# Score accumulation order in the masked attention, and the PSUM pool of the compressed-branch transposes, in a two-layer DSA/SWA/NSA block

A Trainium2 kernel in Tile, reviewed for correctness before it was run.

## The reference

~~~python
import jax, jax.numpy as jnp
from jax import lax
import numpy as np
D_MODEL = 1024
BATCH = 1
SEQ = 256
DEPTH = 2
HEAD_DIM = 64
N_Q_HEADS = 8
N_KV_HEADS = 2
MIX_WIDTH = N_Q_HEADS * HEAD_DIM
KV_WIDTH = N_KV_HEADS * HEAD_DIM
N_MIXERS = 3
D_FF = 4 * D_MODEL
ROPE_THETA = 10000.0
EPS = 1e-6
NEG_INF = -1e30
Q_BLOCK = 128
IDX_HEADS = 4
IDX_DIM = 64
DSA_TOPK_MAX = 256
SWA_WINDOW = 128
CMP_LEN = 32
CMP_STRIDE = 16
CMP_HIDDEN = 256
SLC_LEN = 64
SLC_TOPN = 16
SLC_Q_BLOCK = 64
NSA_WINDOW = 512
FORCE_SCORE = 1e9
IN_SIZES = (
    MIX_WIDTH, KV_WIDTH, KV_WIDTH, IDX_HEADS * IDX_DIM, IDX_DIM, IDX_HEADS,
    MIX_WIDTH, KV_WIDTH, KV_WIDTH,
    MIX_WIDTH, KV_WIDTH, KV_WIDTH, KV_WIDTH, KV_WIDTH, KV_WIDTH, KV_WIDTH, 3 * N_Q_HEADS,
    N_MIXERS * D_MODEL,
)
D_IN = sum(IN_SIZES)
IN_OFFSETS = tuple(int(o) for o in np.cumsum(IN_SIZES)[:-1])
kernel_name = "hybrid_dsa_swa_nsa_block"
def rms_norm(x, g):
    xf = x.astype(jnp.float32)
    y = xf * lax.rsqrt(jnp.mean(xf * xf, axis=-1, keepdims=True) + EPS)
    return (y * g.astype(jnp.float32)).astype(x.dtype)
def rope_tables(seq_len, dim):
    inv_freq = ROPE_THETA ** (-jnp.arange(0, dim, 2, dtype=jnp.float32) / dim)
    ang = jnp.arange(seq_len, dtype=jnp.float32)[:, None] * inv_freq[None, :]
    return jnp.cos(ang), jnp.sin(ang)
def apply_rope(x, cos, sin):
    c = cos[None, :, None, :].astype(x.dtype)
    s = sin[None, :, None, :].astype(x.dtype)
    x1, x2 = jnp.split(x, 2, axis=-1)
    return jnp.concatenate([x1 * c - x2 * s, x2 * c + x1 * s], axis=-1)
def masked_softmax(s, mask):
    p = jax.nn.softmax(jnp.where(mask, s.astype(jnp.float32), NEG_INF), axis=-1)
    return p * mask.astype(jnp.float32)
def to_blocks(t, n_blocks):
    return jnp.swapaxes(t.reshape(t.shape[0], n_blocks, -1, *t.shape[2:]), 0, 1)
def from_blocks(t):
    t = jnp.swapaxes(t, 0, 1)
    return t.reshape(t.shape[0], -1, *t.shape[3:])
def banded_attention(q, k, v, window, sinks):
    B, T, H, D = q.shape
    Hkv = k.shape[2]
    G = H // Hkv
    nb = T // Q_BLOCK
    n_prev = (window + Q_BLOCK - 2) // Q_BLOCK
    pad = n_prev * Q_BLOCK
    width = pad + Q_BLOCK
    kp = jnp.pad(k, ((0, 0), (pad, 0), (0, 0), (0, 0)))
    vp = jnp.pad(v, ((0, 0), (pad, 0), (0, 0), (0, 0)))
    def band(t):
        return jnp.concatenate(
            [t[:, j * Q_BLOCK: j * Q_BLOCK + T].reshape(B, nb, Q_BLOCK, Hkv, D) for j in range(n_prev + 1)], axis=2)
    kb, vb = band(kp), band(vp)
    qb = q.reshape(B, nb, Q_BLOCK, Hkv, G, D)
    r = jnp.arange(Q_BLOCK)[:, None]
    c = jnp.arange(width)[None, :]
    rel = r + pad - c
    kpos = jnp.arange(nb)[:, None, None] * Q_BLOCK - pad + c[None]
    mask = (rel >= 0)[None] & (rel < window)[None] & (kpos >= 0)
    s = jnp.einsum('bnqhgd,bnchd->bnhgqc', qb, kb).astype(jnp.float32) * (D ** -0.5)
    s = jnp.where(mask[None, :, None, None], s, NEG_INF)
    if sinks is not None:
        sink = jnp.broadcast_to(sinks.astype(jnp.float32).reshape(1, 1, Hkv, G, 1, 1), s.shape[:-1] + (1,))
        p = jax.nn.softmax(jnp.concatenate([s, sink], axis=-1), axis=-1)[..., :-1]
    else:
        p = jax.nn.softmax(s, axis=-1)
    o = jnp.einsum('bnhgqc,bnchd->bnqhgd', p.astype(v.dtype), vb)
    return o.reshape(B, T, H, D)
def dsa_attention(q, k, v, iq, ik, iw):
    B, T, H, D = q.shape
    Hkv = k.shape[2]
    G = H // Hkv
    k_top = min(DSA_TOPK_MAX, T // 4)
    nb = T // Q_BLOCK
    kpos = jnp.arange(T)
    gather = jax.vmap(lambda table, idx: table[idx])
    def one_block(inp):
        i, qb, iqb, iwb = inp
        qpos = i * Q_BLOCK + jnp.arange(Q_BLOCK)
        rel = jax.nn.relu(jnp.einsum('bqhd,bsd->bqhs', iqb, ik).astype(jnp.float32) * (IDX_DIM ** -0.5))
        score = jnp.einsum('bqh,bqhs->bqs', iwb.astype(jnp.float32), rel)
        score = jnp.where((kpos[None, :] <= qpos[:, None])[None], score, NEG_INF)
        _, idx = lax.top_k(score, k_top)
        kg, vg = gather(k, idx), gather(v, idx)
        s = jnp.einsum('bqhgd,bqkhd->bqhgk', qb.reshape(B, Q_BLOCK, Hkv, G, D), kg).astype(jnp.float32) * (D ** -0.5)
        p = masked_softmax(s, (idx <= qpos[None, :, None])[:, :, None, None, :])
        o = jnp.einsum('bqhgk,bqkhd->bqhgd', p.astype(v.dtype), vg)
        return o.reshape(B, Q_BLOCK, H, D)
    out = lax.map(one_block, (jnp.arange(nb), to_blocks(q, nb), to_blocks(iq, nb), to_blocks(iw, nb)))
    return from_blocks(out)
def nsa_attention(q, kc, vc, ks, vs, kw, vw, gates, pe_k, pe_v, w_ck1, w_ck2, w_cv1, w_cv2):
    B, T, H, D = q.shape
    Hkv = kc.shape[2]
    G = H // Hkv
    scale = D ** -0.5
    tpos = jnp.arange(T)
    qg = q.reshape(B, T, Hkv, G, D)
    n_cmp = (T - CMP_LEN) // CMP_STRIDE + 1
    cstart = jnp.arange(n_cmp) * CMP_STRIDE
    win = cstart[:, None] + jnp.arange(CMP_LEN)[None, :]
    def compress(t, pe, w1, w2):
        blk = t[:, win] + pe[None, None, :, None, :]
        blk = jnp.swapaxes(blk, 2, 3).reshape(B, n_cmp, Hkv, CMP_LEN * D)
        return jax.nn.relu(blk @ w1) @ w2
    k_cmp = compress(kc, pe_k, w_ck1, w_ck2)
    v_cmp = compress(vc, pe_v, w_cv1, w_cv2)
    cmask = (cstart + CMP_LEN - 1)[None, :] <= tpos[:, None]
    s_cmp = jnp.einsum('bthgd,bchd->bthgc', qg, k_cmp).astype(jnp.float32) * scale
    p_cmp = masked_softmax(s_cmp, cmask[None, :, None, None, :])
    o_cmp = jnp.einsum('bthgc,bchd->bthgd', p_cmp.astype(vc.dtype), v_cmp)
    n_sel = T // SLC_LEN
    n_top = min(SLC_TOPN, n_sel)
    sstart = jnp.arange(n_sel) * SLC_LEN
    overlap = ((cstart[:, None] < sstart[None, :] + SLC_LEN)
               & (cstart[:, None] + CMP_LEN > sstart[None, :])).astype(jnp.float32)
    imp = jnp.einsum('bthgc,cj->bthj', p_cmp, overlap)
    cur = (tpos // SLC_LEN)[:, None]
    jb = jnp.arange(n_sel)[None, :]
    forced = (jb == 0) | (jb == cur) | (jb == cur - 1)
    imp = jnp.where(forced[None, :, None, :], FORCE_SCORE, imp)
    imp = jnp.where((sstart[None, :] <= tpos[:, None])[None, :, None, :], imp, NEG_INF)
    _, sel = lax.top_k(imp, n_top)
    ks_blk = jnp.moveaxis(ks.reshape(B, n_sel, SLC_LEN, Hkv, D), 3, 1)
    vs_blk = jnp.moveaxis(vs.reshape(B, n_sel, SLC_LEN, Hkv, D), 3, 1)
    gather = jax.vmap(jax.vmap(lambda table, idx: table[idx]))
    n_qb = T // SLC_Q_BLOCK
    n_keys = n_top * SLC_LEN
    def one_block(inp):
        i, qb, selb = inp
        qpos = i * SLC_Q_BLOCK + jnp.arange(SLC_Q_BLOCK)
        st = jnp.swapaxes(selb, 1, 2)
        kg = gather(ks_blk, st).reshape(B, Hkv, SLC_Q_BLOCK, n_keys, D)
        vg = gather(vs_blk, st).reshape(B, Hkv, SLC_Q_BLOCK, n_keys, D)
        kpos = (st[..., None] * SLC_LEN + jnp.arange(SLC_LEN)).reshape(B, Hkv, SLC_Q_BLOCK, n_keys)
        valid = jnp.swapaxes(kpos <= qpos[None, None, :, None], 1, 2)
        s = jnp.einsum('bqhgd,bhqkd->bqhgk', qb, kg).astype(jnp.float32) * scale
        p = masked_softmax(s, valid[:, :, :, None, :])
        return jnp.einsum('bqhgk,bhqkd->bqhgd', p.astype(vs.dtype), vg)
    o_slc = from_blocks(lax.map(one_block, (jnp.arange(n_qb), to_blocks(qg, n_qb), to_blocks(sel, n_qb))))
    o_win = banded_attention(q, kw, vw, NSA_WINDOW, None)
    g = jax.nn.sigmoid(gates.reshape(B, T, H, 3))
    return (g[..., 0:1] * o_cmp.reshape(B, T, H, D)
            + g[..., 1:2] * o_slc.reshape(B, T, H, D)
            + g[..., 2:3] * o_win)
def setup_inputs(seed: int = 0) -> dict:
    key = jax.random.key(seed)
    ks = jax.random.split(key, 18)
    def nrm(k, shape, scale):
        return jax.random.normal(k, shape, jnp.float32) * scale
    return {
        "x": nrm(ks[0], (BATCH, SEQ, D_MODEL), 1.0),
        "norm_mix": 1.0 + nrm(ks[1], (DEPTH, D_MODEL), 0.1),
        "w_in": nrm(ks[2], (DEPTH, D_MODEL, D_IN), D_MODEL ** -0.5),
        "q_norm": 1.0 + nrm(ks[3], (DEPTH, N_MIXERS, HEAD_DIM), 0.1),
        "k_norm": 1.0 + nrm(ks[4], (DEPTH, N_MIXERS, HEAD_DIM), 0.1),
        "sinks": nrm(ks[5], (DEPTH, N_Q_HEADS), 1.0),
        "cmp_pe_k": nrm(ks[6], (DEPTH, CMP_LEN, HEAD_DIM), 0.1),
        "cmp_pe_v": nrm(ks[7], (DEPTH, CMP_LEN, HEAD_DIM), 0.1),
        "w_ck1": nrm(ks[8], (DEPTH, CMP_LEN * HEAD_DIM, CMP_HIDDEN), (CMP_LEN * HEAD_DIM) ** -0.5),
        "w_ck2": nrm(ks[9], (DEPTH, CMP_HIDDEN, HEAD_DIM), (CMP_HIDDEN / 2) ** -0.5),
        "w_cv1": nrm(ks[10], (DEPTH, CMP_LEN * HEAD_DIM, CMP_HIDDEN), (CMP_LEN * HEAD_DIM) ** -0.5),
        "w_cv2": nrm(ks[11], (DEPTH, CMP_HIDDEN, HEAD_DIM), (CMP_HIDDEN / 2) ** -0.5),
        "w_branch": nrm(ks[12], (DEPTH, N_MIXERS, MIX_WIDTH, D_MODEL), MIX_WIDTH ** -0.5),
        "w_out": nrm(ks[13], (DEPTH, D_MODEL, D_MODEL), D_MODEL ** -0.5),
        "norm_mlp": 1.0 + nrm(ks[14], (DEPTH, D_MODEL), 0.1),
        "w_up": nrm(ks[15], (DEPTH, D_MODEL, D_FF), D_MODEL ** -0.5),
        "w_down": nrm(ks[16], (DEPTH, D_FF, D_MODEL), D_FF ** -0.5),
    }
def reference(x, norm_mix, w_in, q_norm, k_norm, sinks, cmp_pe_k, cmp_pe_v,
              w_ck1, w_ck2, w_cv1, w_cv2, w_branch, w_out, norm_mlp, w_up, w_down):
    B, T, _ = x.shape
    cos, sin = rope_tables(T, HEAD_DIM)
    def heads(t, n):
        return t.reshape(B, T, n, -1)
    def qk(t, n, gain):
        return apply_rope(rms_norm(heads(t, n), gain), cos, sin)
    for l in range(DEPTH):
        h = rms_norm(x, norm_mix[l])
        z = h @ w_in[l]
        (qa, ka, va, iq, ik, iw, qb, kb, vb,
         qc, kc, vc, ksl, vsl, kwn, vwn, gc, gm) = jnp.split(z, IN_OFFSETS, axis=-1)
        o_a = dsa_attention(qk(qa, N_Q_HEADS, q_norm[l, 0]), qk(ka, N_KV_HEADS, k_norm[l, 0]),
                            heads(va, N_KV_HEADS),
                            apply_rope(heads(iq, IDX_HEADS), cos, sin),
                            apply_rope(heads(ik, 1), cos, sin)[:, :, 0],
                            iw * (IDX_HEADS ** -0.5))
        o_b = banded_attention(qk(qb, N_Q_HEADS, q_norm[l, 1]), qk(kb, N_KV_HEADS, k_norm[l, 1]),
                               heads(vb, N_KV_HEADS), SWA_WINDOW, sinks[l])
        kn = k_norm[l, 2]
        o_c = nsa_attention(qk(qc, N_Q_HEADS, q_norm[l, 2]),
                            qk(kc, N_KV_HEADS, kn), heads(vc, N_KV_HEADS),
                            qk(ksl, N_KV_HEADS, kn), heads(vsl, N_KV_HEADS),
                            qk(kwn, N_KV_HEADS, kn), heads(vwn, N_KV_HEADS),
                            gc, cmp_pe_k[l], cmp_pe_v[l], w_ck1[l], w_ck2[l], w_cv1[l], w_cv2[l])
        o_all = jnp.stack([o_a, o_b, o_c], axis=2).reshape(B, T, N_MIXERS, MIX_WIDTH)
        y = jnp.einsum('btnc,ncd->btnd', o_all, w_branch[l])
        g = jax.nn.sigmoid(gm.reshape(B, T, N_MIXERS, D_MODEL))
        x = x + jnp.sum(g * y, axis=2) @ w_out[l]
        h2 = rms_norm(x, norm_mlp[l])
        x = x + jnp.square(jax.nn.relu(h2 @ w_up[l])) @ w_down[l]
    return x
_drawn_inputs = setup_inputs
def setup_inputs(seed=0):
    import zlib
    import numpy as np
    out = dict(_drawn_inputs(seed))
    spreads = {}
    factors = {'sinks': 4.487, 'cmp_pe_k': 6.368, 'q_norm': 2.691}
    for name, (base, spread) in spreads.items():
        noise = np.random.default_rng([zlib.crc32(name.encode()), seed]).standard_normal(out[name].shape)
        drawn = base * np.exp(spread * noise) if base else spread * noise
        out[name] = __import__('jax').numpy.asarray(drawn.astype(out[name].dtype))
    for name, factor in factors.items():
        out[name] = (out[name] * factor).astype(out[name].dtype)
    return out
~~~

## The kernel before

This version deadlocked:

~~~text
DeadlockException: Deadlock detected!
Tile tabkc_1320_5761 (needed by I-5762, InstTensorTensor from kernel.py::227) is waiting for a slot of tag 'tabkc' of pool 'lay' (bufs=1); all of that tag's slots are held by tabkc_20_241.
Tile o_438_1817 (needed by I-1820, InstMatmult from kernel.py::465) is waiting for a slot of tag 'o' of pool 'ps_o' (bufs=1); all of that tag's slots are held by o_430_1790.
Tile m_450_1856 (needed by I-1857, InstActivation from kernel.py::236) is waiting for a slot of tag 'm' of pool 'mp' (bufs=3); all of that tag's slots are held by m_439_1818, m_444_1832, m_448_1849.
Tile s_602_2453 (needed by I-2454, InstMatmult from kernel.py::555) is waiting for a slot of tag 's' of pool 'ps_s' (bufs=2); all of that tag's slots are held by s_501_2063, s_584_2371.
Tile pr_503_2072 (needed by I-2074, InstActivation from kernel.py::394) is waiting for a slot of tag 'pr' of pool 'pp' (bufs=2); all of that tag's slots are held by pr_459_1889, pr_477_1972.
Tile wh_532_2183 (needed by I-2185, InstTensorCopy from kernel.py::159) is waiting for a slot of tag 'wh' of pool 'wsp' (bufs=5); all of that tag's slots are held by wh_520_2139, wh_522_2147, wh_525_2157, wh_527_2165, wh_530_2175.
Tile raw_551_2257 (needed by I-2258, InstDMACopy from kernel.py::153) is waiting for a slot of tag 'raw' of pool 'wraw' (bufs=3); all of that tag's slots are held by raw_529_2173, raw_534_2191, raw_546_2239.
[cut]
~~~

~~~python
from contextlib import ExitStack
import numpy as np
import concourse.bass as bass
import concourse.tile as tile
from concourse import mybir
from concourse._compat import with_exitstack
F32 = mybir.dt.float32
F32R = mybir.dt.float32r
BF16 = mybir.dt.bfloat16
AF = mybir.ActivationFunctionType
ALU = mybir.AluOpType
AX = mybir.AxisListType
PSUM = bass.MemoryType.PSUM
P = 128
T = 256
NT = 2
D = 1024
KC = D // P
HD = 64
DFF = 4096
DEPTH = 2
EPS = 1e-6
NEG = -1e30
GONE = -3e38
ACT_SET = "exp_and_others"
O_QA, O_KA, O_VA, O_IQ, O_IK, O_IW = 0, 512, 640, 768, 1024, 1088
O_QB, O_KB, O_VB = 1092, 1604, 1732
O_QC, O_KC, O_VC, O_KS, O_VS, O_KW, O_VW = 1860, 2372, 2500, 2628, 2756, 2884, 3012
O_GC, O_GM = 3140, 3164
C_ID = 0
C_M1 = C_ID + P
C_SW = C_M1 + T
C_CM = C_SW + T
C_CV = C_CM + 32
C_BM = C_CV + 32
C_CB = C_BM + 8
C_SB = C_CB + P
C_STK = C_SB + P
C_STV = C_STK + 32
C_N = C_STV + P
def shape_constants():
    c = np.zeros((P, C_N), np.float32)
    r = np.arange(P)
    c[:, C_ID:C_ID + P] = np.eye(P, dtype=np.float32)
    later = (r[None, :] > r[:, None]).astype(np.float32)
    c[:, C_M1 + P:C_M1 + T] = later
    c[:, C_SW:C_SW + P] = (r[None, :] <= r[:, None]).astype(np.float32)
    c[:, C_SW + P:C_SW + T] = later
    for t in range(NT):
        for b in range(16):
            out = ((16 * b + 31 > t * P + r) | (b == 15)).astype(np.float32)
            c[:, C_CM + t * 16 + b] = out
            c[:, C_CV + t * 16 + b] = 1.0 - out
    for h in range(8):
        c[:, C_BM + h] = (r // 16 == h).astype(np.float32)
    inv = np.float32(10000.0) ** (-np.arange(0, HD, 2, dtype=np.float32) / np.float32(HD))
    for t in range(NT):
        ang = (t * P + r).astype(np.float32)[:, None] * inv[None, :].astype(np.float32)
        co, si = np.cos(ang).astype(np.float32), np.sin(ang).astype(np.float32)
        c[:, C_CB + t * HD:C_CB + (t + 1) * HD] = np.concatenate([co, co], 1)
        c[:, C_SB + t * HD:C_SB + (t + 1) * HD] = np.concatenate([-si, si], 1)
    for i in range(64):
        c[i, C_STK + i % 32] = 1.0
        for h in range(8):
            if (i % 32) // 16 == h // 4:
                c[i, C_STV + h * 16 + i % 16] = 1.0
    return c
@with_exitstack
def trunk(ctx: ExitStack, tc: tile.TileContext, A: dict, out: bass.AP):
    nc = tc.nc
    pe, dve, act, pool, sp = nc.tensor, nc.vector, nc.scalar, nc.gpsimd, nc.sync
    def mk(name, bufs=1, space=None):
        kw = {} if space is None else {"space": space}
        return ctx.enter_context(tc.tile_pool(name=name, bufs=bufs, **kw))
    cp = mk("cp")
    lay = mk("lay")
    wraw, wsp = mk("wraw", 3), mk("wsp", 5)
    zp, mp, t4p = mk("zp", 3), mk("mp", 3), mk("t4p", 3)
    hlp, khp = mk("hlp", 1), mk("khp", 2)
    qtp, vtp = mk("qtp", 2), mk("vtp")
    gmp, pp, ptp, otp = mk("gmp", 3), mk("pp", 2), mk("ptp", 2), mk("otp", 2)
    st, sm = mk("st", 2), mk("sm", 3)
    ps_lin = mk("ps_lin", 4, PSUM)
    ps_s = mk("ps_s", 2, PSUM)
    ps_t = mk("ps_t", 1, PSUM)
    ps_o = mk("ps_o", 1, PSUM)
    uid = [0]
    def til(pool_, shape, dt, tag):
        uid[0] += 1
        return pool_.tile(shape, dt, tag=tag, name=f"{tag}_{uid[0]}")
    def bank(pool_, tag, dt=F32):
        return til(pool_, [P, 512], dt, tag)
    ident = cp.tile([P, P], F32, name="ident")
    act.dma_start(out=ident, in_=A["consts"][:, C_ID:C_ID + P])
    xs = []
    for t in range(NT):
        x_t = cp.tile([P, D], F32, name=f"x{t}")
        xs.append(x_t)
    for hf in range(2):
        for t in range(NT):
            sp.dma_start(out=xs[t][:, hf * 512:(hf + 1) * 512], in_=A["x"][0, t * P:(t + 1) * P, hf * 512:(hf + 1) * 512])
    rows = cp.tile([96, P], F32, name="rows")
    for i, key in enumerate(("norm_mix", "norm_mlp")):
        act.dma_start(out=rows[i * 16:(i + 1) * 16, :], in_=A[key].rearrange("l (k p) -> (l k) p", p=P))
    for i, key in enumerate(("cmp_pe_k", "cmp_pe_v")):
        act.dma_start(out=rows[32 + i * 32:64 + i * 32, :], in_=A[key].rearrange("l (a b) d -> (l a) (b d)", b=2))
    con = cp.tile([P, C_N - P], F32, name="con")
    act.dma_start(out=con, in_=A["consts"][:, P:])
    def cst(c0, n):
        return con[:, c0 - P:c0 - P + n]
    qn = cp.tile([P, DEPTH, 3, HD], F32, name="qn")
    kn = cp.tile([P, DEPTH, 3, HD], F32, name="kn")
    for dst, src in ((qn, "q_norm"), (kn, "k_norm")):
        act.dma_start(
            out=dst.rearrange("p l m d -> p (l m d)"),
            in_=A[src].rearrange("l m d -> (l m d)")[None, :].to_broadcast([P, DEPTH * 3 * HD]),
        )
    sink = cp.tile([P, DEPTH * 8], F32, name="sink")
    act.dma_start(out=sink, in_=A["sinks"].rearrange("l h -> (l h)")[None, :].to_broadcast([P, DEPTH * 8]))
    act.preload_act_table_set(ACT_SET)
    rows_ps = bank(ps_o, "o")
    pe.transpose(rows_ps[:, :96], rows, ident[:96, :96])
    cols = cp.tile([P, 96], F32, name="cols")
    dve.tensor_copy(cols, rows_ps[:, :96])
    gcol = cols[:, 0:32].rearrange("p (i l k) -> p i l k", i=2, l=DEPTH)
    pe_t = cols[:, 32:96].rearrange("p (i l a) -> p i l a", i=2, l=DEPTH)
    windows = [cp.tile([P, 8, 66], F32R, name=f"windows{i}") for i in range(2)]
    for w in windows:
        pool.memset(w.bitcast(F32), 0.0)
    nhalf = cp.tile([P, 8], F32, name="nhalf")
    pool.memset(nhalf, -0.5)
    identr = cp.tile([P, P], F32R, name="identr")
    dve.tensor_copy(identr, ident)
    neg_i = cp.tile([P, P], BF16, name="neg_i")
    dve.tensor_scalar(out=neg_i, in0=ident, scalar1=NEG, scalar2=None, op0=ALU.mult)
    m1f = cst(C_M1, T)
    masks = cp.tile([P, 2 * T + 32], BF16, name="masks")
    pool.tensor_copy(masks, cst(C_M1, 2 * T + 32))
    mk_later, mk_sw = masks[:, P:T], masks[:, T:2 * T]
    cb = cst(C_CB, P).rearrange("p (t d) -> p t d", t=NT)
    sb = cst(C_SB, P).rearrange("p (t d) -> p t d", t=NT)
    nsink = cp.tile([P, DEPTH * 8], F32, name="nsink")
    pool.tensor_scalar(out=nsink, in0=sink, scalar1=-1.0, scalar2=None, op0=ALU.mult)
    pool.tensor_scalar(out=kn, in0=kn, scalar1=8.0, scalar2=None, op0=ALU.mult)
    nmask = cp.tile([P, T], F32, name="nmask")
    pool.tensor_scalar(out=nmask, in0=m1f, scalar1=NEG, scalar2=None, op0=ALU.mult)
    def split_psum(hi, lo, src):
        act.copy(hi, src)
        dve.tensor_tensor(out=lo, in0=src, in1=hi.bitcast(F32), op=ALU.subtract)
    def wload(src, kk, n):
        raw = til(wraw, [P, 1024], F32, "raw")
        v = raw[:, :kk * n].rearrange("p (k n) -> p k n", k=kk)
        sp.dma_start(out=v, in_=src)
        return v
    def wsplit(raw2d):
        n = raw2d.shape[-1]
        wh = til(wsp, [P, 512], F32R, "wh")
        wl = til(wsp, [P, 512], F32R, "wl")
        act.copy(wh[:, :n], raw2d)
        dve.tensor_tensor(out=wl[:, :n], in0=raw2d, in1=wh[:, :n].bitcast(F32), op=ALU.subtract)
        return wh[:, :n], wl[:, :n]
    def mm3(ps, ah, al, bh, bl, first, last):
        pe.matmul(ps, lhsT=ah, rhs=bh, start=first, stop=False)
        pe.matmul(ps, lhsT=ah, rhs=bl, start=False, stop=False)
        pe.matmul(ps, lhsT=al, rhs=bh, start=False, stop=last)
    def linear(ps, xh, xl, w, c0, n):
        kc = w.shape[0] // P
        src = w[:, c0:c0 + n].rearrange("(a k p) n -> a p k n", p=P, k=2)
        for a in range(kc // 2):
            raw = wload(src[a], 2, n)
            for j in range(2):
                wh, wl = wsplit(raw[:, j, :])
                k = 2 * a + j
                for t in range(NT):
                    tk = slice(t * P, (t + 1) * P)
                    mm3(ps[t][:, :n], xh[:, k, tk], xl[:, k, tk], wh, wl, k == 0, k == kc - 1)
            yield
    def two_banks():
        return [bank(ps_lin, "lin") for _ in range(NT)]
    def transposed_half(src, t, hf, hi, lo, gain=None):
        ps = bank(ps_s, "s")
        for c in range(4):
            k = hf * 4 + c
            pe.transpose(ps[:, c * P:(c + 1) * P], src[:, k * P:(k + 1) * P], ident)
        tk = slice(t * P, (t + 1) * P)
        if gain is None:
            split_psum(hi[:, hf * 4:hf * 4 + 4, tk], lo[:, hf * 4:hf * 4 + 4, tk], ps.rearrange("p (c q) -> p c q", c=4))
            return
        for c in range(4):
            k = hf * 4 + c
            v = ps[:, c * P:(c + 1) * P]
            act.activation(hi[:, k, tk], v, AF.Copy, scale=gain[:, k:k + 1])
            dve.scalar_tensor_tensor(
                out=lo[:, k, tk], in0=v, scalar=gain[:, k:k + 1], in1=hi[:, k, tk].bitcast(F32),
                op0=ALU.mult, op1=ALU.subtract,
            )
    def x_pair():
        return til(lay, [P, KC, T], F32R, "xTh"), til(lay, [P, KC, T], F32R, "xTl")
    def sum_sq(t):
        junk = til(t4p, [P, D], BF16, "t4")
        ss = til(sm, [P, 1], F32, f"ss{t}")
        act.activation(junk, xs[t], AF.Square, accum_out=ss)
        return ss
    xh, xl = x_pair()
    for hf in range(2):
        for t in range(NT):
            transposed_half(xs[t], t, hf, xh, xl, gcol[:, 0, 0])
    for l in range(DEPTH):
        w_in = A["w_in"][l]
        rstd, hrstd = [], []
        for t in range(NT):
            ss = sum_sq(t)
            v = til(sm, [P, 1], F32, f"ms{t}")
            pool.tensor_scalar(out=v, in0=ss, scalar1=1.0 / D, scalar2=EPS, op0=ALU.mult, op1=ALU.add)
            r = til(lay, [P, 2], F32, f"rstd{t}")
            pool.tensor_tensor(out=r[:, 0:1], in0=v, in1=nhalf[:, 0:1], op=ALU.pow)
            pool.tensor_scalar(out=r[:, 1:2], in0=r[:, 0:1], scalar1=0.5, scalar2=None, op0=ALU.mult)
            rstd.append(r[:, 0:1])
            hrstd.append(r[:, 1:2])
        tabs = {}
        for key, g in (("q", qn), ("k", kn)):
            gs = til(zp, [P, 512], F32, "z")[:, :3 * HD].rearrange("p (m d) -> p m d", m=3)
            pool.tensor_copy(gs[:, :, 0:32], g[:, l, :, 32:64])
            pool.tensor_copy(gs[:, :, 32:64], g[:, l, :, 0:32])
            for kind, base, gg in (("c", cb, g[:, l]), ("s", sb, gs)):
                tb = til(lay, [P, 3, NT, HD], F32, f"tab{key}{kind}")
                pool.tensor_tensor(
                    out=tb,
                    in0=base[:, None].to_broadcast([P, 3, NT, HD]),
                    in1=gg[:, :, None, :].to_broadcast([P, 3, NT, HD]),
                    op=ALU.mult,
                )
                tabs[key + kind] = tb
        def inv_rms(z, h):
            sq = til(mp, [P, 512], F32, "m")[:, :h * HD]
            act.activation(sq, z, AF.Square)
            ss = til(sm, [P, 8], F32, "qss")[:, :h]
            dve.tensor_reduce(out=ss, in_=sq.rearrange("p (h d) -> p h d", h=h), axis=AX.X, op=ALU.add)
            pool.tensor_scalar(out=ss, in0=ss, scalar1=HD * EPS, scalar2=None, op0=ALU.add)
            return ss
        def rope(z, h, ct, s_t):
            y = til(mp, [P, 512], F32, "m")[:, :h * HD]
            w = til(mp, [P, 512], F32, "m")[:, :h * HD]
            z4 = z.rearrange("p (h a d) -> p h a d", h=h, a=2)
            pool.tensor_tensor(
                out=w.rearrange("p (h a d) -> p h a d", h=h, a=2),
                in0=z4[:, :, ::-1, :],
                in1=s_t.rearrange("p (a d) -> p a d", a=2)[:, None].to_broadcast([P, h, 2, 32]),
                op=ALU.mult,
            )
            dve.tensor_tensor(
                out=y.rearrange("p (h d) -> p h d", h=h), in0=z.rearrange("p (h d) -> p h d", h=h),
                in1=ct[:, None, :].to_broadcast([P, h, HD]), op=ALU.mult,
            )
            dve.tensor_tensor(out=y, in0=y, in1=w, op=ALU.add)
            return y
        def q_stack(y, h, dst, t):
            hl = til(hlp, [P, 8, P], F32R, "qhl")
            y3 = y.rearrange("p (h d) -> p h d", h=h)
            act.copy(hl[:, :h, 0:HD], y3)
            dve.tensor_tensor(out=hl[:, :h, HD:P], in0=y3, in1=hl[:, :h, 0:HD].bitcast(F32), op=ALU.subtract)
            for b in range(h // 4):
                ps = bank(ps_t, "t", F32R)
                for i in range(4):
                    pe.transpose(ps[:, i * P:(i + 1) * P], hl[:, b * 4 + i, :], identr)
                act.copy(
                    dst[:, b * 4:b * 4 + 4, t * P:(t + 1) * P],
                    ps.bitcast(F32).rearrange("p (h q) -> p h q", h=4),
                )
        def k_stack(y, h, dst, t):
            hl = til(khp, [P, 2, 192], F32R, "khl")
            y3 = y.rearrange("p (h d) -> p h d", h=h)
            act.copy(hl[:, :h, 0:HD], y3)
            dve.tensor_tensor(out=hl[:, :h, HD:P], in0=y3, in1=hl[:, :h, 0:HD].bitcast(F32), op=ALU.subtract)
            act.copy(hl[:, :h, P:192], hl[:, :h, 0:HD].bitcast(F32))
            ps = bank(ps_t, "t", F32R)
            for i in range(2):
                for g in range(h):
                    pe.transpose(ps[:, (i * h + g) * P:(i * h + g + 1) * P], hl[:, g, i * HD:i * HD + P], identr)
            act.copy(
                dst[:, :, :, t * P:(t + 1) * P],
                ps[:, :2 * h * P].bitcast(F32).rearrange("p (i h q) -> p i h q", i=2, h=h),
            )
        iqT = til(vtp, [P, 4, T], F32R, "iqT")
        ikT = til(vtp, [P, 2, 1, T], F32R, "ikT")
        iw = []
        def indexer():
            ps = two_banks()
            yield from linear(ps, xh, xl, w_in, O_IQ, 324)
            for t in range(NT):
                z = til(zp, [P, 512], F32, "z")[:, :320]
                act.activation(z, ps[t][:, :320], AF.Copy, scale=rstd[t])
                w = til(lay, [P, 4], F32, f"iw{t}")
                dve.tensor_scalar(out=w, in0=ps[t][:, 320:324], scalar1=rstd[t], scalar2=0.0625, op0=ALU.mult, op1=ALU.mult)
                iw.append(w)
                y = rope(z, 5, cb[:, t], sb[:, t])
                q_stack(y[:, :256], 4, iqT, t)
                k_stack(y[:, 256:320], 1, ikT, t)
                yield
        class Mixer:
            pass
        def queries(m, c0, i):
            m.qT = til(qtp, [P, 8, T], F32R, "qT")
            m.rq = [til(lay, [P, 8], F32, f"rq{i}{t}") for t in range(NT)]
            ps = two_banks()
            yield from linear(ps, xh, xl, w_in, c0, 512)
            for t in range(NT):
                z = til(zp, [P, 512], F32, "z")
                act.activation(z, ps[t], AF.Copy, scale=rstd[t])
                y = rope(z, 8, tabs["qc"][:, i, t], tabs["qs"][:, i, t])
                ss = inv_rms(z, 8)
                pool.tensor_tensor(out=m.rq[t], in0=ss, in1=nhalf, op=ALU.pow)
                q_stack(y, 8, m.qT, t)
                yield
        def key_rows(src, t, i, n):
            h = 2 * n
            z = til(zp, [P, 512], F32, "z")[:, :h * HD]
            act.activation(z.rearrange("p (n d) -> p n d", n=n), src, AF.Copy, scale=rstd[t])
            ss = inv_rms(z, h)
            r = til(sm, [P, 8], F32, "rk")[:, :h]
            pool.tensor_tensor(out=r, in0=ss, in1=nhalf[:, :h], op=ALU.pow)
            y = rope(z, h, tabs["kc"][:, i, t], tabs["ks"][:, i, t])
            y3 = y.rearrange("p (h d) -> p h d", h=h)
            dve.tensor_tensor(out=y3, in0=y3, in1=r[:, :, None].to_broadcast([P, h, HD]), op=ALU.mult)
            return y
        def values(ps, c0, t, dst):
            v = ps[:, c0:c0 + P].rearrange("p (g d) -> p g d", g=2)
            for i in range(2):
                act.activation(dst[:, t, :, i, :], v, AF.Copy, scale=rstd[t])
        def new_v(tag):
            return til(vtp, [P, NT, 2, 2, HD], F32, f"vS{tag}")
        def keys_values(m, c0, i, tag):
            m.kT = til(vtp, [P, 2, 2, T], F32R, f"kT{tag}")
            m.v = new_v(tag)
            ps = two_banks()
            yield from linear(ps, xh, xl, w_in, c0, 256)
            for t in range(NT):
                values(ps[t], P, t, m.v)
                k_stack(key_rows(ps[t][:, None, 0:P], t, i, 1), 2, m.kT, t)
                yield
        drop = []
        def top_keys():
            for t in range(NT):
                w = (t + 1) * P
                per = 512 // w
                sc = til(lay, [P, T], F32, f"score{t}")[:, :w]
                for b in range(4 // per):
                    ps = bank(ps_s, "s")
                    p3 = ps.rearrange("p (h k) -> p h k", h=per)
                    for i in range(per):
                        for j in range(2):
                            pe.matmul(p3[:, i, :], lhsT=iqT[:, b * per + i, t * P:(t + 1) * P], rhs=ikT[:, j, 0, :w], start=j == 0, stop=j == 1)
                    rel = til(t4p, [P, per, w], F32, "t4")
                    act.activation(rel, p3, AF.Relu)
                    for i in range(per):
                        h = b * per + i
                        dve.scalar_tensor_tensor(
                            out=sc, in0=rel[:, i, :], scalar=iw[t][:, h:h + 1], in1=nmask[:, T - w:] if h == 0 else sc,
                            op0=ALU.mult, op1=ALU.add,
                        )
                yield
                for r in range(8):
                    m8 = til(sm, [P, 8], F32, f"m8{t}")
                    dve.max(out=m8, in_=sc)
                    dve.match_replace(out=sc, in_to_replace=m8, in_values=sc, imm_value=GONE)
                    if r % 4 == 3:
                        yield
                dr = til(lay, [P, T], BF16, f"drop{t}")[:, :w]
                dve.scalar_tensor_tensor(out=dr, in0=sc, scalar=-2e38, in1=m1f[:, T - w:], op0=ALU.is_gt, op1=ALU.add)
                drop.append(dr)
        def scores(ps3, heads, q, t, rhs, mask):
            n, w = ps3.shape[1], ps3.shape[2]
            mw = mask.shape[-1]
            per = n // len(heads)
            pe.matmul(
                ps3[:, :, w - mw:], lhsT=neg_i, rhs=mask[:, None, :].to_broadcast([P, n, mw]), start=True, stop=False)
            for i, h in enumerate(heads):
                for j in range(2):
                    pe.matmul(ps3[:, i * per:(i + 1) * per, :], lhsT=q[:, h, t * P:(t + 1) * P], rhs=rhs(j, h // 4), start=False, stop=(h == heads[-1] and j == 1))
        def softmax_rows(ps3, rq, sinks=None, gate=None):
            n = ps3.shape[1]
            mx = til(sm, [P, 8], F32, "mx")[:, :n]
            dve.tensor_reduce(out=mx, in_=ps3, axis=AX.X, op=ALU.max, negate=True)
            per = n // len(rq)
            mx3 = mx.rearrange("p (h b) -> p h b", b=per)
            rq3 = bass.AP(tensor=rq[0].tensor, offset=rq[0].offset, ap=[rq[0].ap[0], [1, len(rq)], [0, per]])
            dve.tensor_tensor(out=mx3, in0=mx3, in1=rq3, op=ALU.mult)
            if sinks is not None:
                dve.tensor_tensor(out=mx, in0=mx, in1=sinks, op=ALU.min)
            pr = til(pp, [P, 512], F32, "pr")
            p3 = pr.rearrange("p (r k) -> p r k", r=n)
            den = til(sm, [P, 8], F32, "den")[:, :n]
            for r in range(n):
                act.activation(p3[:, r, :], ps3[:, r, :], AF.Exp, bias=mx[:, r:r + 1], scale=rq[r // per], accum_out=den[:, r:r + 1])
            if sinks is not None:
                es = til(sm, [P, 8], F32, "es")[:, :n]
                dve.tensor_tensor(out=es, in0=mx, in1=sinks, op=ALU.subtract)
                act.activation(es, es, AF.Exp)
                dve.tensor_tensor(out=den, in0=den, in1=es, op=ALU.add)
            dve.reciprocal(den, den)
            if gate is not None:
                d3 = den.rearrange("p (h b) -> p h b", b=gate.shape[-1])
                dve.tensor_tensor(out=d3, in0=d3, in1=gate, op=ALU.mult)
            for r in range(n):
                dve.tensor_scalar(out=p3[:, r, :], in0=p3[:, r, :], scalar1=den[:, r:r + 1], scalar2=None, op0=ALU.mult)
            return pr
        def turned(pr):
            ps = bank(ps_t, "t")
            for i in range(4):
                pe.transpose(ps[:, i * P:(i + 1) * P], pr[:, i * P:(i + 1) * P], ident)
            pt = til(ptp, [P, 512], F32, "pt")
            act.copy(pt, ps)
            return pt
        def rq_of(m, t, heads):
            return [m.rq[t][:, h:h + 1] for h in heads]
        def new_o():
            return til(otp, [P, 4, T], F32R, "oTh"), til(otp, [P, 4, T], F32R, "oTl")
        def finish_o(po, g, t, o):
            p4 = po.rearrange("p (c a q) -> p c a q", c=2, a=2)
            for a in range(2):
                rr = slice(a * 64, (a + 1) * 64)
                hi = o[0][rr, 2 * g:2 * g + 2, t * P:(t + 1) * P]
                act.copy(hi, p4[rr, :, a, :])
                dve.tensor_tensor(out=o[1][rr, 2 * g:2 * g + 2, t * P:(t + 1) * P], in0=p4[rr, :, a, :], in1=hi.bitcast(F32), op=ALU.subtract)
        def lhs_v(v, kt, g):
            return v[:, kt, g].rearrange("p i d -> p (i d)")
        def attend(m, mask, sinks=False):
            m.o = new_o()
            for t in range(NT):
                w = (t + 1) * P
                nh = 4 // (t + 1)
                for g in range(2):
                    po = None
                    for b in range(4 // nh):
                        h0 = 4 * g + b * nh
                        heads = list(range(h0, h0 + nh))
                        ps = bank(ps_s, "s")
                        p3 = ps.rearrange("p (r k) -> p r k", r=nh)
                        scores(p3, heads, m.qT, t, lambda j, g_: m.kT[:, j, g_, :w], mask[t])
                        sk = nsink[:, l * 8 + h0:l * 8 + h0 + nh] if sinks else None
                        pt = turned(softmax_rows(p3, rq_of(m, t, heads), sk))
                        if po is None:
                            po = bank(ps_o, "o")
                        dst = po[:, b * nh * P:(b + 1) * nh * P].rearrange("p (i q) -> p i q", i=nh)
                        p4 = pt.rearrange("p (i k q) -> p i k q", i=nh, q=P)
                        for kt in range(t + 1):
                            pe.matmul(dst, lhsT=lhs_v(m.v, kt, g), rhs=p4[:, :, kt, :], start=kt == 0, stop=kt == t)
                        if b == 4 // nh - 1:
                            finish_o(po, g, t, m.o)
                        yield
        C = Mixer()
        t2, gates = {}, []
        def branch_keys_1(m):
            m.kT = til(vtp, [P, 2, 2, 2, T], F32R, "kTC")
            m.v = [new_v(f"C{b}") for b in range(2)]
            ps = two_banks()
            yield from linear(ps, xh, xl, w_in, O_KC, 512)
            for key in ("k", "v"):
                t2[key] = til(t4p, [P, 2, T], F32, "t4")
            pc = bank(ps_o, "o")
            for t in range(NT):
                src = ps[t].rearrange("p (n s d) -> p n s d", n=2, s=2)[:, :, 0, :]
                vn = til(mp, [P, 512], F32, "m")[:, :P]
                act.activation(vn, ps[t][:, P:2 * P], AF.Copy, scale=rstd[t])
                pe.transpose(pc[:, 256 + t * P:256 + (t + 1) * P], vn, ident)
                values(ps[t], 3 * P, t, m.v[0])
                y = key_rows(src, t, 2, 2)
                pe.transpose(pc[:, t * P:(t + 1) * P], y[:, 0:P], ident)
                k_stack(y[:, P:2 * P], 2, m.kT[:, :, 0], t)
                yield
            for i, key in enumerate(("k", "v")):
                for g in range(2):
                    src = pc[g * 64:(g + 1) * 64, i * T:(i + 1) * T]
                    act.copy(t2[key][0:64, g, :], src)
                    dve.tensor_copy(t2[key][64:128, g, 0:T - 1], src[:, 1:T])
            yield
        def branch_keys_2(m):
            ps = two_banks()
            yield from linear(ps, xh, xl, w_in, O_KW, 280)
            for t in range(NT):
                values(ps[t], P, t, m.v[1])
                gt = til(lay, [P, 24], F32, f"gate{t}")
                act.activation(gt, ps[t][:, 256:280], AF.Tanh, scale=hrstd[t])
                pool.tensor_scalar(out=gt, in0=gt, scalar1=0.5, scalar2=0.5, op0=ALU.mult, op1=ALU.add)
                gates.append(gt.rearrange("p (h b) -> p b h", b=3))
                k_stack(key_rows(ps[t][:, None, 0:P], t, 2, 1), 2, m.kT[:, :, 1], t)
                yield
        kcmp = til(vtp, [P, 2, 32], F32R, "kcmp")
        vcmp = til(vtp, [P, P], F32, "vcmp")
        def compress(i):
            key, w1, w2 = (("k", "w_ck1", "w_ck2"), ("v", "w_cv1", "w_cv2"))[i]
            w2t = til(t4p, [P, 2, 2, HD], F32, "t4")
            for c in range(2):
                sp.dma_start(out=w2t[:, :, c, :], in_=A[w2][l].rearrange("(j p) d -> p j d", p=P))
            gf = til(mp, [P, 16, 2, 15], F32, "m")
            for g in range(2):
                src = t2[key][:, g, :]
                win = bass.AP(tensor=src.tensor, offset=src.offset, ap=[src.ap[0], [2, 16], [16, 15]])
                dve.tensor_tensor(out=gf[:, :, g, :], in0=win, in1=pe_t[:, i, l, :, None].to_broadcast([P, 16, 15]), op=ALU.add)
            for hb in range(2):
                gs = windows[hb]
                for g in range(2):
                    s3 = gf[:, hb * 8:hb * 8 + 8, g, :]
                    act.copy(gs[:, :, g * 16:g * 16 + 15], s3)
                    dve.tensor_tensor(
                        out=gs[:, :, 32 + g * 16:32 + g * 16 + 15], in0=s3,
                        in1=gs[:, :, g * 16:g * 16 + 15].bitcast(F32), op=ALU.subtract,
                    )
            yield
            ph = bank(ps_lin, "lin")
            for u in range(4):
                raw = wload(
                    A[w1][l][u * 512:(u + 1) * 512, :].rearrange("(k p) n -> p k n", p=P), 4, 256
                ).rearrange("p k n -> p (k n)")
                for v in range(2):
                    wh, wl = wsplit(raw[:, v * 512:(v + 1) * 512])
                    for j in range(2):
                        c = u * 4 + v * 2 + j
                        for w in (wh, wl):
                            pe.matmul(
                                ph[:66, :256], lhsT=windows[c // 8][:, c % 8, :], rhs=w[:, j * 256:(j + 1) * 256],
                                start=(c == 0 and w is wh), stop=(c == 15 and w is wl),
                            )
                yield
            hid = til(mp, [P, 512], F32, "m")
            act.copy(hid[:64, :256], ph[:64, :256])
            n = 32 if key == "k" else P
            stk = cst(C_STK, 32) if key == "k" else cst(C_STV, P)
            p2 = bank(ps_lin, "lin")
            for j in range(2):
                pe.matmul(p2[:, j * P:j * P + n], lhsT=hid[:64, j * P:(j + 1) * P], rhs=stk[:64, :], start=True, stop=True)
            hT = til(mp, [P, 512], F32, "m")
            for j in range(2):
                act.activation(hT[:, j * P:j * P + n], p2[:, j * P:j * P + n], AF.Relu)
            p3 = bank(ps_lin, "lin")
            if key == "k":
                for j in range(2):
                    pe.matmul(p3[:, :32], lhsT=w2t[:, j].rearrange("p c d -> p (c d)"), rhs=hT[:, j * P:j * P + 32], start=j == 0, stop=j == 1)
                act.copy(kcmp[0:64, 0, :], p3[0:64, :32])
                act.copy(kcmp[64:128, 1, :], p3[64:128, :32])
                dve.tensor_tensor(out=kcmp[0:64, 1, :], in0=p3[0:64, :32], in1=kcmp[0:64, 0, :].bitcast(F32), op=ALU.subtract)
                dve.tensor_tensor(out=kcmp[64:128, 0, :], in0=p3[64:128, :32], in1=kcmp[64:128, 1, :].bitcast(F32), op=ALU.subtract)
            else:
                for j in range(2):
                    pe.matmul(p3[:, :P], lhsT=hT[:, j * P:(j + 1) * P], rhs=w2t[:, j].rearrange("p c d -> p (c d)"), start=j == 0, stop=j == 1)
                act.copy(vcmp, p3[:, :P])
            yield
        def attend_three(m):
            m.o = new_o()
            bm = cst(C_BM, 8)
            cmp_w = []
            for t in range(NT):
                ps = bank(ps_s, "s")
                p3 = ps[:, :P].rearrange("p (h c) -> p h c", h=8)
                pe.matmul(p3, lhsT=neg_i, rhs=masks[:, None, 2 * T + t * 16:2 * T + t * 16 + 16].to_broadcast([P, 8, 16]), start=True, stop=False)
                for h in range(8):
                    for j in range(2):
                        pe.matmul(p3[:, h, :], lhsT=m.qT[:, h, t * P:(t + 1) * P], rhs=kcmp[:, j, (h // 4) * 16:(h // 4) * 16 + 16], start=False, stop=(h == 7 and j == 1))
                mx = til(sm, [P, 8], F32, "mx")
                dve.tensor_reduce(out=mx, in_=p3, axis=AX.X, op=ALU.max, negate=True)
                pr = til(st, [P, 8, 16], F32, "pcmp")
                dve.tensor_tensor(out=pr, in0=p3, in1=mx[:, :, None].to_broadcast([P, 8, 16]), op=ALU.add)
                dve.tensor_tensor(out=pr, in0=pr, in1=m.rq[t][:, :, None].to_broadcast([P, 8, 16]), op=ALU.mult)
                act.activation(pr, pr, AF.Exp)
                den = til(sm, [P, 8], F32, "den")
                dve.tensor_reduce(out=den, in_=pr, axis=AX.X, op=ALU.add)
                dve.reciprocal(den, den)
                dve.tensor_tensor(out=den, in0=den, in1=gates[t][:, 0, :], op=ALU.mult)
                dve.tensor_tensor(out=pr, in0=pr, in1=den[:, :, None].to_broadcast([P, 8, 16]), op=ALU.mult)
                dve.tensor_tensor(out=pr, in0=pr, in1=cst(C_CV + t * 16, 16)[:, None, :].to_broadcast([P, 8, 16]), op=ALU.mult)
                pt = bank(ps_t, "t")
                pe.transpose(pt[:, :P], pr.rearrange("p h c -> p (h c)"), ident)
                pcT = til(lay, [P, P], F32, f"pcT{t}")
                act.copy(pcT, pt[:, :P])
                cmp_w.append(pcT)
                yield
            for t in range(NT):
                for g in range(2):
                    po = bank(ps_o, "o")
                    ch = til(ptp, [P, 4, P], F32, "pt")
                    for i in range(4):
                        dve.tensor_scalar(out=ch[:, i, :], in0=cmp_w[t], scalar1=bm[:, 4 * g + i:4 * g + i + 1], scalar2=None, op0=ALU.mult)
                    pe.matmul(po, lhsT=vcmp, rhs=ch.rearrange("p i q -> p (i q)"), start=True, stop=False)
                    for b in range(2):
                        heads = [4 * g + 2 * b, 4 * g + 2 * b + 1]
                        h0 = heads[0]
                        dst = po[:, b * 256:(b + 1) * 256].rearrange("p (i q) -> p i q", i=2)
                        if t == 0:
                            ps = bank(ps_s, "s")
                            q4 = ps.rearrange("p (r k) -> p r k", r=4)
                            scores(q4, heads, m.qT, 0, lambda j, g_: m.kT[:, j, :, g_, 0:P], mk_later)
                            gt = gates[0][:, 1:3, h0:h0 + 2].rearrange("p b h -> p h b")
                            pt = turned(softmax_rows(q4, rq_of(m, 0, heads), gate=gt))
                            p4 = pt.rearrange("p (i b q) -> p i b q", i=2, b=2)
                            for br in range(2):
                                pe.matmul(dst, lhsT=lhs_v(m.v[br], 0, g), rhs=p4[:, :, br, :], start=False, stop=(b == 1 and br == 1))
                            if b == 1:
                                finish_o(po, g, t, m.o)
                            yield
                        else:
                            for br in range(2):
                                ps = bank(ps_s, "s")
                                q3 = ps.rearrange("p (r k) -> p r k", r=2)
                                scores(q3, heads, m.qT, 1, lambda j, g_: m.kT[:, j, br, g_, :], mk_later)
                                gt = gates[1][:, 1 + br, h0:h0 + 2, None]
                                pt = turned(softmax_rows(q3, rq_of(m, 1, heads), gate=gt))
                                p4 = pt.rearrange("p (i k q) -> p i k q", i=2, k=2)
                                for kt in range(2):
                                    pe.matmul(dst, lhsT=lhs_v(m.v[br], kt, g), rhs=p4[:, :, kt, :], start=False, stop=(b == 1 and br == 1 and kt == 1))
                                if b == 1 and br == 1:
                                    finish_o(po, g, t, m.o)
                                yield
        both = til(lay, [P, KC, T], F32, "hTh").rearrange("p (t a) q -> p t (a q)", t=NT)
        merged = [both[:, t, :] for t in range(NT)]
        def gate_half(n, hf, dst):
            ps = two_banks()
            yield from linear(ps, xh, xl, w_in, O_GM + n * D + hf * 512, 512)
            sg = til(gmp, [P, NT, 512], F32, "sg")
            for t in range(NT):
                act.activation(sg[:, t, :], ps[t], AF.Tanh, scale=hrstd[t])
            dst.append(sg)
        def branch_half(n, hf, m, sg, first):
            ps = two_banks()
            cs = slice(hf * 512, (hf + 1) * 512)
            yield from linear(ps, m.o[0], m.o[1], A["w_branch"][l][n], hf * 512, 512)
            for t in range(NT):
                y = merged[t][:, cs] if first else til(mp, [P, 512], F32, "m")
                dve.scalar_tensor_tensor(out=y, in0=sg[hf][:, t, :], scalar=1.0, in1=ps[t], op0=ALU.add, op1=ALU.mult)
                if not first:
                    dve.tensor_tensor(out=merged[t][:, cs], in0=merged[t][:, cs], in1=y, op=ALU.add)
        def run(*gens):
            for g in gens:
                for _ in g:
                    pass
        def weave(main, side, every):
            n = 0
            for g in main:
                for _ in g:
                    n += 1
                    if n % every == 0:
                        next(side, None)
        MA, MB = Mixer(), Mixer()
        sgA, sgB, sgC = [], [], []
        run(indexer(), queries(MB, O_QB, 1), keys_values(MB, O_KB, 1, "B"))
        side = top_keys()
        weave([queries(MA, O_QA, 0), keys_values(MA, O_KA, 0, "A")], side, 2)
        run(side)
        side = attend(MB, (mk_later, mk_sw), sinks=True)
        weave([gate_half(1, 0, sgB), gate_half(1, 1, sgB)], side, 1)
        run(side)
        side = attend(MA, drop)
        weave([queries(C, O_QC, 2), branch_keys_1(C), branch_keys_2(C), compress(0), compress(1)], side, 3)
        run(side)
        side = attend_three(C)
        weave([
            branch_half(1, 0, MB, sgB, True), branch_half(1, 1, MB, sgB, True),
            gate_half(0, 0, sgA), gate_half(0, 1, sgA),
            branch_half(0, 0, MA, sgA, False), branch_half(0, 1, MA, sgA, False),
            gate_half(2, 0, sgC), gate_half(2, 1, sgC),
        ], side, 2)
        run(side)
        mh, ml = x_pair()
        for hf in range(2):
            run(branch_half(2, hf, C, sgC, False))
            for t in range(NT):
                transposed_half(merged[t], t, hf, mh, ml)
        hh, hl_ = til(lay, [P, KC, T], F32R, "hTh"), til(lay, [P, KC, T], F32R, "hTl")
        for hf in range(2):
            cs = slice(hf * 512, (hf + 1) * 512)
            ps = two_banks()
            run(linear(ps, mh, ml, A["w_out"][l], hf * 512, 512))
            for t in range(NT):
                dve.scalar_tensor_tensor(out=xs[t][:, cs], in0=ps[t], scalar=0.5, in1=xs[t][:, cs], op0=ALU.mult, op1=ALU.add)
                transposed_half(xs[t], t, hf, hh, hl_, gcol[:, 1, l])
        r2 = []
        for t in range(NT):
            ss = sum_sq(t)
            r = til(lay, [P, 1], F32, f"r2{t}")
            dve.tensor_scalar(out=r, in0=ss, scalar1=1.0 / D, scalar2=EPS, op0=ALU.mult, op1=ALU.add)
            dve.reciprocal(r, r)
            r2.append(r)
        acc = [[bank(ps_lin, "lin") for _ in range(NT)] for _ in range(2)]
        NG = DFF // 512
        def up(gi):
            ph = [bank(p_, t_) for p_, t_ in ((ps_s, "s"), (ps_s, "s"), (ps_t, "t"), (ps_o, "o"))]
            src = A["w_up"][l][:, gi * 512:(gi + 1) * 512].rearrange("(a k p) n -> a p k n", p=P, k=2)
            for a in range(KC // 2):
                raw = wload(src[a], 2, 512)
                for j in range(2):
                    wh, wl = wsplit(raw[:, j, :])
                    k = 2 * a + j
                    for f in range(4):
                        fs = slice(f * P, (f + 1) * P)
                        mm3(ph[f][:, :T], wh[:, fs], wl[:, fs], hh[:, k, :], hl_[:, k, :], k == 0, k == KC - 1)
            ah, al = new_o()
            for b in range(2):
                r = til(mp, [P, 512], F32, "m")
                for i in range(2):
                    act.activation(r[:, i * T:(i + 1) * T], ph[2 * b + i][:, :T], AF.Relu)
                s = til(zp, [P, 512], F32, "z")
                dve.tensor_tensor(out=s, in0=r, in1=r, op=ALU.mult)
                s3 = s.rearrange("p (f q) -> p f q", f=2)
                act.copy(ah[:, 2 * b:2 * b + 2, :], s3)
                dve.tensor_tensor(out=al[:, 2 * b:2 * b + 2, :], in0=s3, in1=ah[:, 2 * b:2 * b + 2, :].bitcast(F32), op=ALU.subtract)
            return ah, al
        def down(gi, a_):
            ah, al = a_
            end = gi == NG - 1
            order = [(f, hf) for hf in range(2) for f in range(4)] if end else [(f, hf) for f in range(4) for hf in range(2)]
            raws = {}
            for n_, (f, hf) in enumerate(order):
                row = gi * 512 + f * P
                if end:
                    if f % 2 == 0:
                        src = A["w_down"][l][row:row + 2 * P, hf * 512:(hf + 1) * 512].rearrange("(k p) n -> p k n", p=P)
                        raw = wload(src, 2, 512)
                    wh, wl = wsplit(raw[:, f % 2, :])
                else:
                    if hf == 0:
                        raw = wload(A["w_down"][l][row:row + P, :].rearrange("p (k n) -> p k n", k=2), 2, 512)
                    wh, wl = wsplit(raw[:, hf, :])
                for t in range(NT):
                    tk = slice(t * P, (t + 1) * P)
                    mm3(acc[hf][t], ah[:, f, tk], al[:, f, tk], wh, wl, gi == 0 and f == 0, end and f == 3)
                if end and f == 3:
                    yield hf
        prev = up(0)
        for gi in range(1, NG):
            nxt = up(gi)
            run(down(gi - 1, prev))
            prev = nxt
        if l + 1 < DEPTH:
            xh, xl = x_pair()
        for hf in down(NG - 1, prev):
            cs = slice(hf * 512, (hf + 1) * 512)
            for t in range(NT):
                dve.scalar_tensor_tensor(out=xs[t][:, cs], in0=acc[hf][t], scalar=r2[t], in1=xs[t][:, cs], op0=ALU.mult, op1=ALU.add)
                if l + 1 < DEPTH:
                    transposed_half(xs[t], t, hf, xh, xl, gcol[:, 0, l + 1])
                else:
                    sp.dma_start(out=out[0, t * P:(t + 1) * P, cs], in_=xs[t][:, cs])
_INS = ["x", "norm_mix", "w_in", "q_norm", "k_norm", "sinks", "cmp_pe_k", "cmp_pe_v",
        "w_ck1", "w_ck2", "w_cv1", "w_cv2", "w_branch", "w_out", "norm_mlp", "w_up", "w_down"]
def kernel(**inputs):
    import concourse.bacc as bacc
    from concourse.bass_utils import run_bass_kernel_spmd
    nc = bacc.Bacc("TRN2", target_bir_lowering=False, num_devices=1)
    arrays, aps = {}, {}
    def give(name, a):
        arrays[f"in_{name}"] = a
        aps[name] = nc.dram_tensor(f"in_{name}", a.shape, mybir.dt.from_np(a.dtype), kind="ExternalInput").ap()
    for name in _INS:
        give(name, np.ascontiguousarray(inputs[name]))
    give("consts", shape_constants())
    out = nc.dram_tensor("out_0", (1, T, D), F32, kind="ExternalOutput").ap()
    with tile.TileContext(nc) as tc:
        trunk(tc, aps, out)
    r = run_bass_kernel_spmd(nc, [arrays], core_ids=[0])
    return r.results[0]["out_0"]
~~~

## The change

The score routine now runs the q·k matmuls first and adds the −1e30 mask through a closing matmul, so a score bank can start filling before its mask is needed. The transposes of the compressed keys and values move from the single-slot `o` pool to the four-slot `lin` pool. That leaves the `o` bank to the attention generator, which is interleaved with the same key projections.

~~~diff
--- before.py
+++ after.py
@@ -371,13 +371,12 @@
         def scores(ps3, heads, q, t, rhs, mask):
             n, w = ps3.shape[1], ps3.shape[2]
             mw = mask.shape[-1]
             per = n // len(heads)
-            pe.matmul(
-                ps3[:, :, w - mw:], lhsT=neg_i, rhs=mask[:, None, :].to_broadcast([P, n, mw]), start=True, stop=False)
             for i, h in enumerate(heads):
                 for j in range(2):
-                    pe.matmul(ps3[:, i * per:(i + 1) * per, :], lhsT=q[:, h, t * P:(t + 1) * P], rhs=rhs(j, h // 4), start=False, stop=(h == heads[-1] and j == 1))
+                    pe.matmul(ps3[:, i * per:(i + 1) * per, :], lhsT=q[:, h, t * P:(t + 1) * P], rhs=rhs(j, h // 4), start=(i == 0 and j == 0), stop=False)
+            pe.matmul(ps3[:, :, w - mw:], lhsT=neg_i, rhs=mask[:, None, :].to_broadcast([P, n, mw]), start=False, stop=True)
         def softmax_rows(ps3, rq, sinks=None, gate=None):
             n = ps3.shape[1]
             mx = til(sm, [P, 8], F32, "mx")[:, :n]
             dve.tensor_reduce(out=mx, in_=ps3, axis=AX.X, op=ALU.max, negate=True)
@@ -456,9 +455,9 @@
             ps = two_banks()
             yield from linear(ps, xh, xl, w_in, O_KC, 512)
             for key in ("k", "v"):
                 t2[key] = til(t4p, [P, 2, T], F32, "t4")
-            pc = bank(ps_o, "o")
+            pc = bank(ps_lin, "lin")
             for t in range(NT):
                 src = ps[t].rearrange("p (n s d) -> p n s d", n=2, s=2)[:, :, 0, :]
                 vn = til(mp, [P, 512], F32, "m")[:, :P]
                 act.activation(vn, ps[t][:, P:2 * P], AF.Copy, scale=rstd[t])
~~~

## The check

The check is the build for the chip, then a run in the instruction-level simulator with its race detector on. The run must end, and the outputs must be finite and agree with the reference within bounds. The ways it can end:

A. it passes
B. a data race: two accesses to the same memory (SBUF, PSUM or DRAM) that nothing orders, a PSUM bank conflict among them
C. a semaphore race: a wait that different increments can meet, or an increment or clear that is not ordered with a wait and can change what the wait sees
D. deadlock or hang: instructions wait on each other for ever, whether the build finds the cycle, the simulator stops, or the run times out
E. NaN or inf turns up in an output or on the way
F. wrong values: finite, but they differ from the reference by more than the check allows
G. a read of memory that was never written or still holds another tile's data, or an access out of bounds
H. the build refuses the kernel: no space, an operand or instruction that the hardware rules do not allow, or a check of the builder such as low-precision accumulation
I. the chip stops the program with an error

## The review, before the run

**Slots (the earlier deadlock).** In `attend` at t = 1, `nh` is 2, so one `po` stays live across a `yield` between b = 0 and b = 1. The weave ran `branch_keys_1` in that gap. There `pc` wanted the only `o` slot, while `po` needed work queued behind `pc` through the `m` and `t` tags. With `pc = bank(ps_lin, "lin")` that crossing is gone. While `attend(MA, drop)` runs, the main side first-writes no `o` tile.

First writes of one tag follow code order. It is therefore enough that, in code order, live tiles never exceed the slots:
- `lin` (4): `branch_keys_1` holds `ps[0]`, `ps[1]` and `pc`, which is 3. All three are dead before `branch_keys_2` writes its two. `compress` uses `ph`, `p2` and `p3`, and the MLP's `acc` uses exactly 4 with nothing else.
- `t` (1): `q_stack`, `k_stack`, `turned` and the compressed `pt` each fill and drain with no yield between.
- `s` (2): one live in the attention code, two in `up`.
- `m` (3): `vn` is dead after its transpose. `key_rows` peaks at `y` and `w`, and `queries` at two.
- `t4` (3): `t2["k"]`, `t2["v"]` and one `w2t` make exactly 3. `t2["k"]` is dead before the second `w2t`.
- `oTh`/`oTl` (2): this is the tight one. `C.o` is first written at the fourth `next(side)` of `attend_three`, at main step 8. The last read of `MB.o` is in `branch_half(1,1)` at step 4. So `MA.o` and `C.o` are the only two live.
- `qT` (2): MB and MA, then MA and C. `sg` (3): at most two live.
- `lay` (1): `both` is last read by `transposed_half(merged...)` before `hh` is written under the same tag. `xTh` likewise passes from `xh` to `mh` to the next `xh`.

**Written-bits in `scores`.** This place deserves the least trust. Only `start=(i == 0 and j == 0)` sets the flag, on the first head's columns. By the Trainium skill's PSUM page, that flag clears the bits of the whole 2 KiB bank in the written quadrants. All 128 partitions are written, so every other head finds clear bits. Its j = 0 matmul overwrites, its j = 1 matmul adds, and the mask matmul adds. Stale data or NaN in a recycled bank is replaced, not summed. The old form already needed this at w = 256 with `mk_later` (128 wide).

**Order of those matmuls.** Head 1's columns are disjoint from the flagged matmul, so a reorder would lose head 1's first term. All q·k matmuls of one call are on PE and become ready together, since `heads` never crosses a group of four. Tile also serialises same-bank accesses within a tensor. The mask matmul overlaps every head's columns, so it follows them all, and `tensor_reduce` reads everything afterwards.

**Group end.** `stop=True` now sits on the mask matmul. The same skill page says this flag has no observable effect on the chip.

**Numerics.** qk + (−1e30) rounds to the mask value just as −1e30 + qk did. `drop` may hold 2, giving −2e30, and exp is still 0. Every row keeps at least its own key in the causal and band masks. The top-64 drop mask leaves at least one legal key per row.

**`pc` itself.** Four fp32 transposes fill four disjoint 128-column ranges. A later flag clears bits but not data. Readers are ACT and DVE copies after both t passes. Shape and dtype match the other `lin` tiles, and PSUM remains 4+2+1+1 = 8 banks.

**Uninitialised reads.** `t2[64:128, g, 255]` is never written, but the window pattern reaches at most 2·15 + 16·14 = 254. The unused columns of `windows` are memset. `kcmp` is written in all four quarter blocks.

**Other checks.** With four selection blocks and a 512 window over 256 tokens, both NSA branches reduce to causal attention, so `mk_later` is right. The hi/lo products through j = 0 and j = 1 give all four terms. There are no manual semaphores.

Chances: A 85%, B 1%, C 1%, D 4%, E 1%, F 4%, G 2%, H 2%, I 0%.

Forecast: A

## The result

The version passed the check.

## Why

**The single `o` bank.** The earlier run decides this part. The first number after the tag in each reported tile name is the running creation count that `til` puts there, and it fits a count of the weave with `every` = 3.

`queries(C, ...)` yields six times: four from `linear`, two from its token loop. At step 9, after the third `linear` step of `branch_keys_1`, the third `next(side)` reaches t = 1, g = 0, b = 0 of `attend` and creates `o_430`. The last `linear` step then takes names 431 to 435, and `t2` takes 436 and 437. `pc` is 438 and the first `vn` is `m_439`. So in code order the holder `o_430` comes first and the waiter `o_438` second. The work that would release `o_430` comes third: the fourth `next(side)` at step 12, whose probabilities are `pr_459`.

The edges of the old cycle follow from that order:
- `o_438` waits for `o_430`, which is not released before the b = 1 matmul and `finish_o`.
- That matmul needs the `turned` bank created after `pr_459`. Tag `t` has one slot, and the `k_stack` of t = 1 comes before it in code order.
- That `k_stack` needs `key_rows` of t = 1, whose Square output is `m_450`.
- `m_450` waits for `m_439`, `m_444` and `m_448`: the first `vn`, the first `y` and the second `vn`. All three are read by transposes into `pc`.

With `pc = bank(ps_lin, "lin")` the first edge is gone. Its slot depends only on earlier code: `branch_keys_1` holds two of the four `lin` slots, and `pc` is the third. The passing build confirms that no other cycle was left. A slip such as placing `pc` in the one-slot `t` pool would have been risky again, since it would be live while `k_stack` asks for that tag (not run).

**The score bank.** `start=(i == 0 and j == 0)` fires once per call. It clears the written-bits of the whole bank and overwrites only the first head's columns. Each later head's j = 0 matmul finds clear bits and overwrites, j = 1 adds, and the closing mask matmul adds.

Three small slips could give finite wrong scores on a chip (none run):
- With `start=(j == 0)`, each new head would clear the bits of the heads before it. The mask matmul would then overwrite their scores in the masked columns.
- With the flag on the mask matmul, that matmul would wipe the scores it should add to.
- With no flag at all, stale sums from the bank's last use could be added.

**Order inside the bank.** The mask matmul overlaps every head's columns, so it follows them all. The flagged matmul and another head's first matmul touch disjoint columns, so overlap does not order them. Tile's tracking by bank does, and all of them are issued on PE. `dve.tensor_reduce(out=mx, in_=ps3, ...)` reads after the whole group. The pass is consistent with this, because the simulator follows the written-bits.

**Mask arithmetic.** In fp32, a score added to about −1e30 vanishes whichever comes first. In the masks passed to `scores`, each row keeps at least one legal key, so the row maximum is a real score.

**What is not settled.** The two halves of the change were not run apart. By the count above, moving `pc` alone removes the edge, and `scores` is no link in it: `run(side)` has traced all of `top_keys` before `attend(MA, drop)` starts. The earlier version stopped at the build, so its mask-first scores were never checked for values. The deadlock report is also cut, and the entries for `tabkc`, `s`, `pr`, `wh` and `raw` were not traced link by link.

## On a chip

The Trainium skill's PSUM page says that on trn2 the written-bits act per 32-partition quadrant and column; the score matmuls write all 128 partitions, so the code does not depend on that difference. The ScalarE page gives Exp a measured error of up to 165 ULP for inputs in [1, 2), and a computed one of up to 187 ULP over [−10, 10]; no chip run shown tells whether the bounds hold there. Nothing shown settles how float32r products on a chip affect the hard choice of 64 keys in `top_keys`.

## The review in hindsight

The forecast was right. The deciding step was to name the old crossing and then check that "the main side first-writes no `o` tile" while `attend(MA, drop)` is woven in. It then recounted `lin` at three of four slots instead of trusting the larger pool.

On `scores` it tested the single start flag against whole-bank clearing, and it saw that disjoint heads need an order of their own.

One argument carries less weight than it seems to: "The old form already needed this at w = 256 with `mk_later`". That is true as a reading of the code, but the old form never got past the build and so vouches for no values. The tile numbers in the report would also have let the crossing be counted out exactly, at steps 9 and 12, rather than described.

## What to carry to other kernels

When generators are interleaved, list the tiles that stay live across a `yield`, and check that the other side asks for no slot of a one-slot tag before the holder's last use in code order. Where the kernel puts creation numbers in its tile names, as `til` does here, a deadlock report lets that order be counted exactly. When accumulation groups are open together in disjoint columns of one PSUM bank and their matmuls are reordered, recheck that only the first one issued carries the start flag and that it writes every quadrant the others write, because it clears the bits of the whole bank in the quadrants it writes and not just its own columns.
